# A change to a kernel

A Trainium2 kernel in raw Bass for eight cores. Each change is traced through the code before it is run; then its result is given, and at the end why.

## The inputs

From the reference program:

~~~python
D_MODEL = 1024
BATCH = 1
SEQ = 1024
DEPTH = 1
N_META = 16
HEAD_DIM = 64
CONV_WIDTH = D_MODEL // 4
CONV_HEADS = CONV_WIDTH // HEAD_DIM
CONV_K = 3
POOL_WIDTH = D_MODEL // 4
POOL_WINDOWS = (2, 4, 8, 16)
N_POOL_GROUPS = len(POOL_WINDOWS)
PG = POOL_WIDTH // N_POOL_GROUPS
ATTN_WIDTH = D_MODEL // 2
ATTN_HEADS = ATTN_WIDTH // HEAD_DIM
MIX_WIDTH = CONV_WIDTH + POOL_WIDTH + ATTN_WIDTH
IN_WIDTH = 3 * CONV_WIDTH + POOL_WIDTH + 3 * ATTN_WIDTH
D_FF = 4 * D_MODEL
Q_BLOCK = 128
EPS = 1e-6
SPLITS = (CONV_WIDTH, 2 * CONV_WIDTH, 3 * CONV_WIDTH,
          3 * CONV_WIDTH + POOL_WIDTH,
          3 * CONV_WIDTH + POOL_WIDTH + ATTN_WIDTH,
          3 * CONV_WIDTH + POOL_WIDTH + 2 * ATTN_WIDTH)
kernel_name = "hybrid_conv_pool_stickbreak_trunk"
_drawn_inputs = setup_inputs
def setup_inputs(seed: int = 0) -> dict:
    key = jax.random.key(seed)
    ks = jax.random.split(key, 12)
    f32 = jnp.float32
    nrm = lambda k, s: jax.random.normal(k, s, f32)
    return {
        "x": nrm(ks[0], (BATCH, SEQ, D_MODEL)),
        "meta_tokens": nrm(ks[1], (N_META, D_MODEL)),
        "g_mix": 1.0 + 0.02 * nrm(ks[2], (DEPTH, D_MODEL)),
        "w_in": nrm(ks[3], (DEPTH, D_MODEL, IN_WIDTH)) * D_MODEL ** -0.5,
        "w_conv": nrm(ks[4], (DEPTH, CONV_K, CONV_WIDTH)) * CONV_K ** -0.5,
        "w_pool": nrm(ks[5], (DEPTH, N_POOL_GROUPS, PG, PG)) * PG ** -0.5,
        "pool_scale": 1.0 + 0.02 * nrm(ks[6], (DEPTH, POOL_WIDTH)),
        "w_out": nrm(ks[7], (DEPTH, MIX_WIDTH, D_MODEL)) * MIX_WIDTH ** -0.5,
        "g_mlp": 1.0 + 0.02 * nrm(ks[8], (DEPTH, D_MODEL)),
        "w_up": nrm(ks[9], (DEPTH, D_MODEL, D_FF)) * D_MODEL ** -0.5,
        "w_down": nrm(ks[10], (DEPTH, D_FF, D_MODEL)) * D_FF ** -0.5,
        "g_final": 1.0 + 0.02 * nrm(ks[11], (D_MODEL,)),
    }
def setup_inputs(seed=0):
    import zlib
    import numpy as np
    out = dict(_drawn_inputs(seed))
    spreads = {}
    factors = {'meta_tokens': 2.744,
     'g_mix': 2.988,
     'pool_scale': 31.506,
     'g_mlp': 13.403,
     'g_final': 7.973}
    for name, (base, spread) in spreads.items():
        noise = np.random.default_rng([zlib.crc32(name.encode()), seed]).standard_normal(out[name].shape)
        drawn = base * np.exp(spread * noise) if base else spread * noise
        out[name] = __import__('jax').numpy.asarray(drawn.astype(out[name].dtype))
    for name, factor in factors.items():
        out[name] = (out[name] * factor).astype(out[name].dtype)
    return out
~~~

## The kernel

This version passes the check below. Parts that the changes do not touch are left out, as marked.

~~~python
from contextlib import ExitStack
import concourse.bass as bass
from concourse import mybir
F32 = mybir.dt.float32
F32R = mybir.dt.float32r
BF16 = mybir.dt.bfloat16
ALU = mybir.AluOpType
AXIS = mybir.AxisListType
ACT = mybir.ActivationFunctionType
P = 128
BANK = 512
EPS = 1e-6
CORES = 8
D, SEQ, N_META, D_FF = 1024, 1024, 16, 4096
HD, CONV, POOL, ATTN = 64, 256, 256, 512
WINDOWS = (2, 4, 8, 16)
MASKED = -float(2 ** 40)
KT = D // P
LP = N_META + SEQ
NB = SEQ // P
OWN = P // NB
HALO = 2 * OWN
PAIRS = ATTN // P
PW = 2 * P
Z_BANKS = (2, 3, 4, 7)
Z_RING = len(Z_BANKS)
Y_BANK = 5
OUT_BANKS = (6, 1)
UP_BANKS = (0, 7, 2)
TURN_BANKS = (3, 4)
H_BANKS = (3, 2, 4, 5)
SUM_BANKS = (5, 6)
V_CHUNKS = 4
Q_AT = V_CHUNKS
POOL_AT = Q_AT + PAIRS
K_AT = POOL_AT + 2
CONV_UNITS = [("cc", 0), ("cx", 0), ("cb", 0), ("cc", 1), ("cx", 1), ("cb", 1)]
CONV_AT = K_AT + PAIRS
OUT_AT = CONV_AT + len(CONV_UNITS)
DEEP_AT = OUT_AT + 3
MLP_AT = OUT_AT + KT
FG = D_FF // BANK
MLP = [("up", f, j) for j0 in (0, 2) for f in (0, 1) for j in (j0, j0 + 1)] + [("up", 2, j) for j in range(4)]
# ... lines 44 to 46 left out
CHUNKS = MLP_AT + len(MLP)
CW = 1024
WHOLE_KEYS = 3
K_SPLIT = N_META + P * WHOLE_KEYS
Q_WHOLE = PW - 2 * OWN * WHOLE_KEYS
HEAD_X = 272
HEAD_G = BANK + HEAD_X
HEAD_W = HEAD_G + D // P
ROW_RING = 4
ROW_OWN, ROW_META, ROWS = NB, NB + 1, NB + 2
G_MIX, G_MLP, SCALE, TAPS, NVEC = 0, 8, 16, 18, 24
def chunk_of(kind, f, j):
    return MLP_AT + MLP.index((kind, f, j))
def trunk(nc, head_in, xt, x_rows, vecs, w_pool, g_final, w_all, out):
    cursor = [-(-nc.sbuf_base // 64) * 64]
    def region(size):
        start = cursor[0]
        cursor[0] += -(-size // 32) * 32
        return start
    def at(name, shape, dt, offset):
        return nc.alloc_sbuf_tensor_at(name, shape, dt, offset=offset)
    XT = region(2 * KT * LP * 4)
    VR = region((NB + 1) * ATTN * 4)
    KR = region(2 * PAIRS * LP * 4)
    QR = region(2 * PAIRS * PW * 4)
    AR = region(2 * V_CHUNKS * CW * 4)
    RB = region(LP * 4)
    KF = region(2 * K_SPLIT * 4)
    RING = region(3 * 2 * CW * 4)
    RAW = region(4 * CW * 4)
    HI_LO = 2 * CW * 4
    RING_B = 3
    RING_C = 7
    FEAT = XT + RING_C * HI_LO
    xt_hl = at("xt_hl", [P, 2, KT, LP], F32R, XT)
# ... lines 82 to 86 left out
    KHALF = 2 * LP * 4
    x_pack = at("x_pack", [P, 2, KT, P], F32R, KR + 2 * KHALF)
    META_LO = 32
    x_meta = at("x_meta", [P, KT, META_LO + N_META], F32R, KR)
    v_meta = at("v_meta", [P, ATTN], F32, KR + 2048)
    diag_hi = at("diag_hi", [P, LP], F32R, KR + 4096)
    diag_lo = at("diag_lo", [P, LP], F32R, KR + 4096 + LP * 4)
    k_hl = [at(f"k_hl{p}", [P, 2, K_SPLIT], F32R, KR + p * KHALF) for p in range(PAIRS)]
    k_tail = [at(f"k_tail{p}", [P, LP - K_SPLIT], F32, KR + p * KHALF + 2 * K_SPLIT * 4) for p in range(PAIRS)]
    Q_AT_END = KR + 3 * KHALF + 2 * K_SPLIT * 4 + (LP - K_SPLIT) * 4
    q_tail = at("q_tail", [P, PAIRS, Q_WHOLE], F32, Q_AT_END)
    q_hi = at("q_hi", [P, PAIRS, PW], F32R, QR)
    q_lo = at("q_lo", [P, PAIRS, PW], F32R, QR + PAIRS * PW * 4)
    r_row = at("r_row", [P, LP], F32, RB)
    x_tok = at("x_tok", [P, D], F32, RB)
    kf = at("kf", [P, 2, K_SPLIT], F32, KF)
    ones = at("ones", [P, P], F32, KF)
# ... lines 104 to 112 left out
    later = at("later", [P, 2, 2, PW], F32, o + 20480)
# ... lines 114 to 121 left out
    g_final_b = at("g_final_b", [P, D], F32, o + 24576)
    o_sum = at("o_sum", [P, D], F32, o + 28672)
    h = at("h", [P, D], F32, VR)
    junk = at("junk", [P, D], F32, VR + 4096)
    o_buf = at("o_buf", [P, D], F32, VR + 8192)
    o_gain = at("o_gain", [P, D], F32, VR + 12288)
    o = KR + 2 * KHALF + 2 * KT * P * 4
    un = at("un", [P, NB, HALO], F32, o)
    win_a = at("win_a", [P, NB, HALO], F32, o + 1024)
    win_b = at("win_b", [P, NB, HALO], F32, o + 2048)
    pooled = at("pooled", [P, 2, P], F32, o + 3072)
    o = KR + 3 * CW * 4
    cc = at("cc", [P, NB, OWN + 2], F32, o)
    prod = at("prod", [P, NB, OWN + 2], F32, o + 576)
    r_sq = at("r_sq", [P, NB, OWN + 2], F32, o + 1152)
    conv = at("conv", [P, NB, OWN], F32, o + 1728)
# ... lines 138 to 144 left out
    raw = [at(f"raw{i}", [P, CW], F32, RAW + i * 4096) for i in range(4)]
    raw += [at(f"raw{i}", [P, CW], F32, KR + (i - 4) * 4096) for i in range(4, 7)]
    raw += [at(f"raw{i}", [P, CW], F32, KR + 2 * KHALF + (i - 7) * 4096) for i in range(7, 11)]
    EXTRA = region(3 * CW * 4)
# ... lines 149 to 151 left out
    RING_DEEP = len(ring_deep)
    def const(name, shape, dt):
        n = 1
        for s in shape[1:]:
            n *= s
        return at(name, shape, dt, region(n * (2 if dt == BF16 else 4)))
# ... lines 158 to 163 left out
    mixed = const("mixed", [P, 4, P], F32)
# ... lines 165 to 170 left out
    H_SPLITS = range(MLP_AT, MLP_AT + 6)
    RAW_AT = DEEP_AT + 1
    RAW_RING = (11, 12, 13, 14, 0, 1, 2, 3)
    RAW_DEEP = (4, 5, 6, 11, 12, 13, 14, 0, 1, 2, 7, 8, 9, 10, 3)
    def raw_slot(n):
        if n < POOL_AT:
            return n % 4
        return RAW_RING[(n - POOL_AT) % len(RAW_RING)] if n < RAW_AT else RAW_DEEP[(n - RAW_AT) % len(RAW_DEEP)]
    def raw_before(n):
        return max((i for i in range(n) if raw_slot(i) == raw_slot(n)), default=None)
    def loaded(n):
        return 16 * sum(raw_slot(i) == raw_slot(n) for i in range(n + 1))
    def parts(n):
        if n < V_CHUNKS:
            return tuple(w[:, 2 * n:2 * n + 2, :].rearrange("p k n -> p (k n)") for w in (wv_hi, wv_lo))
        hi, lo = ring_b[n % RING_B] if n < DEEP_AT else ring_deep[(n - DEEP_AT) % RING_DEEP]
        return hi[:], lo[:]
    K_CUTS = [(0, K_SPLIT), (K_SPLIT, 320), (K_SPLIT + 320, 320)]
    ROW_CUTS = [(5, N_META, BANK), (6, N_META + BANK, BANK), (7, 0, N_META)]
    K_UNITS = [("k", p, c) for p in range(PAIRS) for c in range(3)]
    UNITS = [("pool", 0), ("pool", 1)] + K_UNITS[:2] + [("map", 0)] + K_UNITS[2:] + CONV_UNITS
    UNIT_ATTN = UNITS.index(("k", 2, 0))
    UNIT_CONV = UNITS.index(("cc", 0))
    X_PARTS = [(0, 0, HEAD_X), (0, HEAD_X, 256), (0, HEAD_X + 256, LP - HEAD_X - 256)] + [(k, 0, LP) for k in range(1, KT)]
    FIRST = sum(k == 0 for k, _, _ in X_PARTS)
    WARM_STEPS = 10
    def value_raw(k):
        return head[:, 0:ATTN] if k == 0 else raw[k // 2][:, (k % 2) * ATTN:(k % 2 + 1) * ATTN]
    def x_part(i):
        k, c0, w = X_PARTS[i]
        return head[:, ATTN:ATTN + w] if i == 0 else x_raw[:, k, c0:c0 + w]
    def x_gain(k):
        return head[:, HEAD_G + k:HEAD_G + k + 1]
    TILES = [(7, 6, 5), (4,), (3,), (2,), (1,), (0,), (-1,)]
    NT = len(TILES)
    SLOTS = 2 * NT
    WHOLE_TILES = range(NT, 10)
    def split(t):
        return t not in WHOLE_TILES
    def splits_to(t):
        return sum(split(i) for i in range(t + 1))
    def carries_to(t):
        return sum(split(i) and i % NT > 0 for i in range(t + 1))
    def first(b):
        return max(b, 0)
    def width(b):
        return PW - 2 * OWN * first(b)
    def rows(b):
        return P if b >= 0 else N_META
    def keys(b):
        return slice(N_META + P * b, N_META + P * (b + 1)) if b >= 0 else slice(0, N_META)
    def offset(t, b):
        return sum(2 * width(i) for i in TILES[t % NT] if i > b)
    def cols(t):
        return sum(2 * width(i) for i in TILES[t % NT])
    def trows(t):
        return rows(TILES[t % NT][-1])
    def piece(view, t, b, a):
        o = offset(t, b) + a * width(b)
        return view[0:rows(b), o:o + width(b)]
    def both(view, t, b):
        o = offset(t, b)
        return view[0:rows(b), o:o + 2 * width(b)].rearrange("p (a n) -> p a n", a=2)
    STEPS = [(u, k) for u in range(UNIT_ATTN, len(UNITS)) for k in range(KT)]
    SHARES = {-1: 12, 0: 12, 1: 12, 2: 12, 3: 8, 4: 8, 5: 8, 6: 8, 7: 8, 8: 8}
    OUT_SLOTS = {0: 10, 1: 11, 2: 12, 3: 13}
    def steps_in(s):
        begin = sum(n for i, n in SHARES.items() if i < s)
        return STEPS[begin:begin + SHARES.get(s, 0)]
    def units_in(s):
        return [u for u, k in steps_in(s) if k == KT - 1]
    def out_in(s):
        return [k for k, i in OUT_SLOTS.items() if i == s]
    def chunk_unit(u):
        kind, i = UNITS[u][:2]
        return {"pool": POOL_AT, "k": K_AT}[kind] + i if kind in ("pool", "k") else CONV_AT + u - UNIT_CONV
    def halved(u):
        return UNITS[u][0] == "k" and UNITS[u][2] == 0
    def k_rank(u):
        return sum(halved(i) for i in range(u))
    def last_unit(n):
        return max(u for u in range(len(UNITS)) if UNITS[u][0] != "map" and chunk_unit(u) == n)
    def splits_after(u):
        return [n for n in range(POOL_AT + RING_B, DEEP_AT) if last_unit(n - RING_B) == u]
    EARLY_SPLITS = {11: (0, 1), 12: (2, 3), 13: (4,)}
    def splits_in(s):
        return ([n for u in units_in(s - 1) for n in splits_after(u)] + [DEEP_AT + i for i in EARLY_SPLITS.get(s, ())])
    SPLITS = list(range(Q_AT, POOL_AT + RING_B)) + [n for u in range(UNIT_ATTN) for n in splits_after(u)]
    SPLITS += [n for s in range(SLOTS) for n in splits_in(s)] + list(range(H_SPLITS[0], CHUNKS))
    assert sorted(SPLITS) == list(range(Q_AT, CHUNKS))
    def split_rank(n):
        return SPLITS.index(n) + 1
    def quarter(i):
        return slice((i % 2) * PW, (i % 2 + 1) * PW)
    AHEAD = 4
    LAST_TURN = chunk_of("up", FG - 1, 3) + AHEAD + 4
    UP_END = {chunk_of("up", f, 3): f for f in range(FG)}
    with ExitStack() as ctx:
        psum = ctx.enter_context(nc.psum_tensor("psum", [P, 8, BANK], F32))
        def sem(name):
            return ctx.enter_context(nc.semaphore(name))
# ... lines 272 to 274 left out
        head_loaded, wv_first_made, packed, zeros_made = sem("head_loaded"), sem("wv_first_made"), sem("packed"), sem("zeros_made")
        raw_loaded = [sem(f"raw_loaded{i}") for i in range(len(raw))]
        wv_hi_done, wv_lo_done = sem("wv_hi_done"), sem("wv_lo_done")
        consts_made, tri_made, dve_step, pool_step = sem("consts_made"), sem("tri_made"), sem("dve_step"), sem("pool_step")
        hi_done, lo_done, out_used, mlp_used = sem("hi_done"), sem("lo_done"), sem("out_used"), sem("mlp_used")
        x_hi_done, x_lo_done, sq_made, sq_zero = sem("x_hi_done"), sem("x_lo_done"), sem("sq_made"), sem("sq_zero")
        row_loaded = [sem(f"row_loaded{i}") for i in range(ROW_RING)]
        ms_ready, sd_ready, diag_made, row_ready, r_ready = (
            sem("ms_ready"), sem("sd_ready"), sem("diag_made"), sem("row_ready"), sem("r_ready"))
        r_tok_made, v_meta_made = sem("r_tok_made"), sem("v_meta_made")
        v_ready, v_saved = sem("v_ready"), sem("v_saved")
        q_part, q_saved, q_turned, q_hi_made, q_lo_made, q_tail_made = (
            sem("q_part"), sem("q_saved"), sem("q_turned"), sem("q_hi_made"), sem("q_lo_made"), sem("q_tail_made"))
        proj_ready, proj_free, k_hi_made, k_lo_made = sem("proj_ready"), sem("proj_free"), sem("k_hi_made"), sem("k_lo_made")
# ... lines 289 to 291 left out
        later_zero, later_added, sp_hi_made = sem("later_zero"), sem("later_added"), sem("sp_hi_made")
# ... lines 293 to 302 left out
        o_made = [sem("o_made0"), sem("o_made1")]
        def used(n):
            if n < POOL_AT:
                return q_part, n - Q_AT + 1
            if n < OUT_AT:
                return proj_ready, last_unit(n) + 1
            if n < MLP_AT - 2:
                return out_used, n - OUT_AT + 1
            if n < MLP_AT:
                return part_ready, 2
            kind, f, j = MLP[n - MLP_AT]
            if kind == "up" and j == 3:
                return up_ready, f + 1
            return mlp_used, sum(MLP[i][0] == "down" or MLP[i][2] < 3 for i in range(n - MLP_AT + 1))
        block = ctx.enter_context(nc.Block())
        @block.sync
        def _(sp_eng):
            def load_chunk(n):
                before = raw_before(n)
                if before is not None and before < V_CHUNKS:
                    sp_eng.wait_ge(wv_lo_done, 2 * before + 2)
                elif before is not None:
                    sp_eng.wait_ge(lo_done, split_rank(before))
                elif raw_slot(n) == 14:
                    sp_eng.wait_ge(v_ready, NB + 1)
                elif 4 <= raw_slot(n) < 11:
                    sp_eng.wait_ge(z_ready, NT if raw_slot(n) < 7 else SLOTS)
                sp_eng.dma_start(raw[raw_slot(n)][:], w_all[n]).then_inc(raw_loaded[raw_slot(n)], 16)
            def load_x(i):
                k, c0, w = X_PARTS[i]
                sp_eng.dma_start(x_raw[:, k, c0:c0 + w], xt[:, k, c0:c0 + w]).then_inc(x_loaded[i], 16)
            def load_row(i):
                if i >= ROW_RING:
                    sp_eng.wait_ge(sq_made, i - ROW_RING + 1)
                n = N_META if i == ROW_META else P
                sp_eng.dma_start(row[i % ROW_RING][0:n, :], x_rows[i, 0:n, :]).then_inc(row_loaded[i % ROW_RING], 16)
            sp_eng.dma_start(head[:], head_in).then_inc(head_loaded, 16)
            for i in range(1, FIRST):
                load_x(i)
            sp_eng.dma_start(raw[0][:, ATTN:CW], w_all[0, :, ATTN:CW]).then_inc(raw_loaded[0], 16)
            sp_eng.wait_ge(head_loaded, 16)
            load_x(FIRST)
            for j in range(1, V_CHUNKS):
                load_chunk(j)
                load_x(FIRST + 2 * j - 1)
                load_x(FIRST + 2 * j)
            sp_eng.dma_start(vec[:], vecs).then_inc(vec_loaded, 16)
            sp_eng.wait_ge(consts_made, 1)
            for g in range(len(WINDOWS)):
# ... lines 352 to 366 left out
            for n in range(2):
                sp_eng.wait_ge(o_made[n], 1)
                sp_eng.dma_start(out[:, n * BANK:(n + 1) * BANK], o_buf[:, n * BANK:(n + 1) * BANK]).then_inc(stored, 16)
            sp_eng.wait_ge(stored, 32)
        @block.gpsimd
        def _(pool):
            steps = [0]
            def link(ins):
                steps[0] += 1
                ins.then_inc(pool_step, 1)
                pool.wait_ge(pool_step, steps[0])
            nc.gpsimd.memset(pool_w[:], 0.0).then_inc(consts_made, 1)
            link(nc.gpsimd.memset(ones[:], 1.0))
            for eye in (ident, ident_bf):
# ... lines 381 to 387 left out
            link(nc.gpsimd.memset(neg_f[:], -1.0))
            nc.gpsimd.affine_select(out=neg_f[:], in_=neg_f[:], compare_op=ALU.is_gt, fill=0.0, base=1,
                                    pattern=[[-1, P]], channel_multiplier=1).then_inc(consts_made, 1)
            pool.wait_ge(wv_lo_done, 1)
            for q in (q_hi, q_lo):
                nc.gpsimd.memset(q[:].bitcast(F32), 0.0).then_inc(consts_made, 1)
            pool.wait_ge(x_lo_done, len(X_PARTS))
            nc.gpsimd.memset(q_tail[:], 0.0).then_inc(consts_made, 1)
            def split_k(u):
                _, p, c = UNITS[u]
                c0, w = K_CUTS[c]
                pool.wait_ge(k_hi_made, k_rank(u) + 1)
                nc.gpsimd.tensor_tensor(k_hl[p][:, 1, c0:c0 + w], kf[:, k_rank(u) % 2, 0:w], k_hl[p][:, 0, c0:c0 + w].bitcast(F32),
                                        ALU.subtract).then_inc(k_lo_made, 1)
            pool.wait_ge(v_ready, NB + 1)
            nc.gpsimd.memset(later[:], 0.0).then_inc(later_zero, 1)
            for u in range(UNIT_ATTN):
                if halved(u):
                    split_k(u)
            for u in units_in(-1):
                if halved(u):
                    split_k(u)
            def add_later(t):
                g, n = t // NT, t % NT
                for i, b in enumerate(TILES[n]):
# ... lines 413 to 416 left out
                    if i == 0:
                        if t == NT:
                            pool.wait_ge(s_ready, NT)
                            nc.gpsimd.memset(later[:], 0.0).then_inc(later_zero, 1)
                        pool.wait_ge(later_zero, g + 1)
                        pool.wait_ge(sp_made, t + 1)
                        if n:
                            pool.wait_ge(later_added, g * (NT - 1) + n)
                            pool.wait_ge(s_ready, t)
                            pool.wait_ge(l_lo_made, min(t, NT) - 1)
                    else:
                        pool.wait_ge(pool_step, steps[0])
                    old = later[:, n % 2 if i == 0 else (n + 1) % 2, :, o:PW]
                    ins = nc.gpsimd.tensor_tensor(later[:, (n + 1) % 2, :, o:PW], old, src, ALU.add)
# ... lines 431 to 442 left out
        def _(act):
            def split_hi(n):
                act.wait_ge(raw_loaded[raw_slot(n)], loaded(n))
                if n >= DEEP_AT + RING_C:
                    act.wait_ge(*used(n - RING_DEEP))
                elif n >= DEEP_AT:
                    act.wait_ge(proj_ready, len(UNITS))
                elif n >= Q_AT + RING_B:
                    act.wait_ge(*used(n - RING_B))
                nc.scalar.activation(parts(n)[0], raw[raw_slot(n)][:], ACT.Copy).then_inc(hi_done, 1)
            def square(i):
                n = N_META if i == ROW_META else P
                col = 0 if i == ROW_META else i + 1
                act.wait_ge(row_loaded[i % ROW_RING], 16 * (i // ROW_RING + 1))
                act.wait_ge(sq_zero, 1)
                v = row[i % ROW_RING][0:n, :]
                nc.scalar.activation(v, v, ACT.Square, accum_out=r_tok[0:n, col:col + 1]).then_inc(sq_made, 1)
            nc.scalar.preload_act_table_set("sqrt_and_others")
            for k in range(KT):
                if k == 1 or k and k % 2 == 0:
                    act.wait_ge(raw_loaded[raw_slot(k // 2)], loaded(k // 2))
                if k >= 1:
                    nc.scalar.activation(wv_hi[:, k, :], value_raw(k), ACT.Copy).then_inc(wv_hi_done, 1)
                for i, (kk, c0, w) in enumerate(X_PARTS):
                    if kk != k:
                        continue
                    act.wait_ge(head_loaded if i == 0 else x_loaded[i], 16)
                    nc.scalar.activation(xt_hl[:, 0, k, c0:c0 + w], x_part(i), ACT.Copy, scale=x_gain(k)).then_inc(x_hi_done, 1)
            for i in range(ROW_RING):
                square(i)
# ... lines 473 to 482 left out
            def save_v(b, n):
                act.wait_ge(v_ready, n + 1)
                nc.scalar.activation(v_all[:, b + 1, :], psum[:, b, :], ACT.Copy, scale=r_tok[:, b + 1:b + 2]).then_inc(v_saved, 1)
# ... lines 486 to 498 left out
            def k_high(u):
                _, p, c = UNITS[u]
                c0, w = K_CUTS[c]
                act.wait_ge(proj_free, u + 1)
                nc.scalar.activation(k_hl[p][:, 0, c0:c0 + w], kf[:, k_rank(u) % 2, 0:w], ACT.Copy).then_inc(k_hi_made, 1)
            def queries_hi():
                act.wait_ge(q_turned, 1)
                act.wait_ge(consts_made, 11)
                for j in range(2):
                    r = slice(HD * j, HD * (j + 1))
                    nc.scalar.activation(q_tail[r, :, :].rearrange("p a (b t) -> p a b t", t=2 * OWN)[..., j * OWN:(j + 1) * OWN],
                                         psum[r, 4, :].rearrange("p (a b t) -> p a b t", a=PAIRS, b=NB)[:, :, WHOLE_KEYS:, :],
                                         ACT.Copy, scale=HD ** -0.5).then_inc(q_tail_made, 1)
                    nc.scalar.activation(q_hi[r, :, :].rearrange("p a (b t) -> p (a b) t", b=NB)[:, :, j * OWN:(j + 1) * OWN],
                                         psum[r, 4, :].rearrange("p (b t) -> p b t", t=OWN), ACT.Copy,
                                         scale=HD ** -0.5).then_inc(q_hi_made, 1)
# ... lines 515 to 540 left out
            def weights(t):
                act.wait_ge(s_ready, t + 1)
                if t >= 2:
                    act.wait_ge(a_used, t - 1)
                r, w = trows(t), cols(t)
                src, dst = psum[0:r, Z_BANKS[t % Z_RING], 0:w], a_buf[0:r, t % 2, 0:w]
                nc.scalar.activation(dst, src, ACT.Exp).then_inc(a_made, 1)
            def features_hi(g):
                act.wait_ge(a_used, NT * (g + 1))
                if g == 0:
                    act.wait_ge(z_ready, NT)
                else:
                    act.wait_ge(proj_ready, len(UNITS))
                for j in range(2):
                    r = slice(HD * j, HD * (j + 1))
                    dst = feat_attn[g][r, 0].rearrange("p a (b t) -> p (a b) t", b=NB)
                    src = psum[r, Y_BANK, :].rearrange("p (b t) -> p b t", t=2 * OWN)[:, :, j * OWN:(j + 1) * OWN]
                    nc.scalar.activation(dst, src, ACT.Copy).then_inc(y_hi_made, 1)
# ... lines 559 to 572 left out
            def turned_hi(i):
                act.wait_ge(hf_made, i + 1)
                nc.scalar.activation(ht_hi[:, 2 * i:2 * i + 2, :].rearrange("p k t -> p (k t)"), hf[:, i // 2, quarter(i)],
                                     ACT.Copy).then_inc(ht_hi_made, 1)
            def mt_high(f):
                act.wait_ge(m_turned, f + 1)
                if f >= 2:
                    act.wait_ge(*used(chunk_of("down", f - 2, 3)))
                nc.scalar.activation(mt_hi[:, f % 2, :], psum[:, TURN_BANKS[f % 2], :], ACT.Copy).then_inc(mt_hi_made, 1)
# ... lines 582 to 619 left out
        def _(dve):
            steps = [0]
            def link(ins):
                steps[0] += 1
                ins.then_inc(dve_step, 1)
                dve.wait_ge(dve_step, steps[0])
            def split_lo(n):
                hi, lo = parts(n)
                dve.wait_ge(hi_done, split_rank(n))
                nc.vector.tensor_tensor(lo, raw[raw_slot(n)][:], hi.bitcast(F32), ALU.subtract).then_inc(lo_done, 1)
            nc.vector.memset(r_tok[:], 0.0).then_inc(sq_zero, 1)
            nc.vector.memset(zeros_bf[:], 0.0).then_inc(zeros_made, 1)
            dve.wait_ge(head_loaded, 16)
            nc.vector.tensor_copy(wv_hi[:, 0, :], value_raw(0)).then_inc(wv_first_made, 1)
            for k in range(KT):
# ... lines 635 to 639 left out
                for i, (kk, c0, w) in enumerate(X_PARTS):
# ... lines 641 to 643 left out
                    nc.vector.scalar_tensor_tensor(xt_hl[:, 1, k, c0:c0 + w], x_part(i), x_gain(k), xt_hl[:, 0, k, c0:c0 + w].bitcast(F32),
                                                   ALU.mult, ALU.subtract).then_inc(x_lo_done, 1)
            dve.wait_ge(consts_made, 2)
            nc.vector.tensor_scalar(neg_one[:], ones[:], -1.0, None, ALU.mult).then_inc(tri_made, 1)
            nc.vector.tensor_copy(ones_r[:], ones[:])
            dve.wait_ge(x_lo_done, len(X_PARTS))
            for x in range(2):
                src = xt_hl[:, x, :, N_META:LP].rearrange("p k (b t) -> p k b t", t=P)[..., P - OWN:P]
                nc.vector.tensor_copy(x_pack[:, x].rearrange("p k (b t) -> p k b t", t=OWN), src.bitcast(F32)).then_inc(packed, 1)
            for x, c in ((0, slice(0, META_LO)), (1, slice(META_LO, META_LO + N_META))):
                src = xt_hl[:, x, :, 0:c.stop - c.start]
                nc.vector.tensor_copy(x_meta[:, :, c], src.bitcast(F32)).then_inc(packed, 1)
            dve.wait_ge(consts_made, 8)
            nc.vector.tensor_copy(neg_tri[:], neg_f[:]).then_inc(tri_made, 1)
            dve.wait_ge(vec_loaded, 16)
            def own(n):
                return r_row[:, N_META:LP].rearrange("p (b t) -> p b t", t=P)[:, :, P - n:P]
            def unit_psum(u, n):
                return psum[:, u % 2, 0:NB * n].rearrange("p (b t) -> p b t", b=NB)
            split_lo(Q_AT)
            dve.wait_ge(sq_made, ROWS)
            nc.vector.tensor_scalar(r_tok[:], r_tok[:], 1.0 / D, EPS, ALU.mult, ALU.add).then_inc(ms_ready, 1)
            dve.wait_ge(sd_ready, 1)
            nc.vector.reciprocal(r_tok[:], r_tok[:]).then_inc(r_tok_made, 1)
# ... lines 668 to 670 left out
            for r, d in ((r_tok_hi, diag_hi), (r_tok_lo, diag_lo)):
                nc.vector.tensor_tensor(d[:, N_META:LP].rearrange("p (b t) -> p b t", t=P),
                                        r[:, 1:NB + 1].bitcast(F32).unsqueeze(2).broadcast_to([P, NB, P]),
                                        ident[:].unsqueeze(1).broadcast_to([P, NB, P]), ALU.mult).then_inc(diag_made, 1)
                nc.vector.tensor_scalar(d[0:N_META, 0:N_META], ident[0:N_META, 0:N_META], r[0:N_META, 0:1].bitcast(F32), None,
                                        ALU.mult).then_inc(diag_made, 1)
            for n in (Q_AT + 1, Q_AT + 2):
                split_lo(n)
# ... lines 679 to 688 left out
            def save_k(u):
                _, p, c = UNITS[u]
                c0, w = K_CUTS[c]
                dve.wait_ge(proj_ready, u + 1)
                if halved(u):
                    if k_rank(u) >= 2:
                        dve.wait_ge(k_lo_made, k_rank(u) - 1)
                    dst = kf[:, k_rank(u) % 2, 0:w]
                else:
                    dst = k_tail[p][:, c0 - K_SPLIT:c0 - K_SPLIT + w]
                nc.vector.tensor_tensor(dst, psum[:, u % 2, 0:w], r_row[:, c0:c0 + w], ALU.mult).then_inc(proj_free, 1)
            def queries_lo():
                for j in range(2):
                    r = slice(HD * j, HD * (j + 1))
                    hi, lo = (q[r, :, :].rearrange("p a (b t) -> p (a b) t", b=NB)[:, :, j * OWN:(j + 1) * OWN]
                              for q in (q_hi, q_lo))
                    dve.wait_ge(q_hi_made, j + 1)
                    nc.vector.scalar_tensor_tensor(lo, psum[r, 4, :].rearrange("p (b t) -> p b t", t=OWN), HD ** -0.5,
                                                   hi.bitcast(F32), ALU.mult, ALU.subtract).then_inc(q_lo_made, 1)
            def mix_pool(u, j):
                link(nc.vector.tensor_tensor(un[:], unit_psum(u, HALO), own(HALO), ALU.mult))
                nc.vector.sem_inc(proj_free, 1)
                H = HALO
# ... lines 712 to 718 left out
                    ins = nc.vector.scalar_tensor_tensor(
                        pooled[r, j, :].rearrange("p (b t) -> p b t", b=NB), sums[r, :, OWN:H], 1.0 / WINDOWS[2 * j + i],
                        un[r, :, OWN:H], ALU.mult, ALU.subtract)
                    link(ins)
                nc.vector.sem_inc(pooled_made, 1)
            def mix_conv(u, kind, j):
                n = OWN if kind == "cb" else OWN + 2
                both = psum[:, u % 2, 0:2 * NB * n].rearrange("p (s b t) -> p b t s", s=2, b=NB)
                if (kind, j) == ("cc", 0):
                    dve.wait_ge(z_ready, NT)
                    link(nc.vector.tensor_tensor(r_sq[:], own(OWN + 2), own(OWN + 2), ALU.mult))
                dst = {"cc": cc, "cx": prod, "cb": mixed[:, j, :].rearrange("p (b t) -> p b t", b=NB)}[kind]
                link(nc.vector.tensor_reduce(dst[:], both, AXIS.X, ALU.add))
                nc.vector.sem_inc(proj_free, 1)
                if kind == "cc":
                    link(nc.vector.tensor_tensor(cc[:], cc[:], r_sq[:], ALU.mult))
                elif kind == "cx":
                    link(nc.vector.tensor_tensor(prod[:], prod[:], cc[:], ALU.mult))
                else:
                    link(nc.vector.tensor_tensor(dst, dst, conv[:], ALU.mult))
            def convolve(j):
                w = [vec[:, TAPS + 3 * j + i:TAPS + 3 * j + i + 1] for i in range(3)]
                link(nc.vector.tensor_scalar(conv[:], prod[:, :, 0:OWN], w[0], None, ALU.mult))
                for i in (1, 2):
                    link(nc.vector.scalar_tensor_tensor(conv[:], prod[:, :, i:i + OWN], w[i], conv[:], ALU.mult, ALU.add))
                link(nc.vector.tensor_tensor(conv[:], conv[:], own(OWN), ALU.mult))
            def save_mixer(u):
                kind, j = UNITS[u]
                dve.wait_ge(proj_ready, u + 1)
                if kind == "map":
                    for j in range(2):
                        link(nc.vector.tensor_scalar(mixed[:, 2 + j, :], psum[:, u % 2, j * P:(j + 1) * P],
                                                     vec[:, SCALE + j:SCALE + j + 1], None, ALU.mult))
                    nc.vector.sem_inc(proj_free, 1)
                elif kind == "pool":
                    mix_pool(u, j)
                else:
                    mix_conv(u, kind, j)
            def split_mixed():
                dve.wait_ge(proj_ready, len(UNITS))
                link(nc.vector.tensor_copy(feat_mixed[:, 0], mixed[:]))
                nc.vector.tensor_tensor(feat_mixed[:, 1], mixed[:], feat_mixed[:, 0].bitcast(F32),
                                        ALU.subtract).then_inc(mixed_split, 1)
# ... lines 762 to 795 left out
            def features_lo(g):
                for j in range(2):
                    r = slice(HD * j, HD * (j + 1))
                    hi = feat_attn[g][r, 0].rearrange("p a (b t) -> p (a b) t", b=NB)
                    lo = feat_attn[g][r, 1].rearrange("p a (b t) -> p (a b) t", b=NB)
                    src = psum[r, Y_BANK, :].rearrange("p (b t) -> p b t", t=2 * OWN)[:, :, j * OWN:(j + 1) * OWN]
                    dve.wait_ge(y_hi_made, 2 * g + j + 1)
                    nc.vector.tensor_tensor(lo, src, hi.bitcast(F32), ALU.subtract).then_inc(y_lo_made, 1)
# ... lines 804 to 822 left out
            def add_h(i):
                c = slice(i * PW, (i + 1) * PW)
                dve.wait_ge(part_ready, i // 2 + 1)
                nc.vector.tensor_tensor(h[:, c], psum[:, OUT_BANKS[i // 2], quarter(i)], x_tok[:, c], ALU.add).then_inc(h_added, 1)
            def gain_h(i):
                g = vec[:, G_MLP + 2 * i:G_MLP + 2 * i + 2].unsqueeze(2).broadcast_to([P, 2, P])
                dve.wait_ge(h_turned, i + 1)
                nc.vector.tensor_tensor(hf[:, i // 2, quarter(i)].rearrange("p (k t) -> p k t", k=2),
                                        psum[:, H_BANKS[i], 0:PW].rearrange("p (k t) -> p k t", k=2), g,
                                        ALU.mult).then_inc(hf_made, 1)
            def turned_lo(i):
                hi = ht_hi[:, 2 * i:2 * i + 2, :].rearrange("p k t -> p (k t)")
                dve.wait_ge(ht_hi_made, i + 1)
                nc.vector.tensor_tensor(ht_lo[:, 2 * i:2 * i + 2, :].rearrange("p k t -> p (k t)"), hf[:, i // 2, quarter(i)],
                                        hi.bitcast(F32), ALU.subtract).then_inc(ht_lo_made, 1)
            def mt_low(f):
                dve.wait_ge(mt_hi_made, f + 1)
                nc.vector.tensor_tensor(mt_lo[:, f % 2, :], psum[:, TURN_BANKS[f % 2], :], mt_hi[:, f % 2, :].bitcast(F32),
                                        ALU.subtract).then_inc(mt_lo_made, 1)
# ... lines 842 to 879 left out
        def _(pe):
            def wait_chunk(n):
                pe.wait_ge(lo_done, split_rank(n))
            def value_step(b, bank, k):
                c, m = keys(b), rows(b)
                for i, (x, w) in enumerate(((0, wv_hi), (0, wv_lo), (1, wv_hi))):
                    ins = nc.tensor.matmul(psum[0:m, bank, :], xt_hl[:, x, k, c], w[:, k, :], start=(k == 0 and i == 0),
                                           stop=(k == KT - 1 and i == 2))
                if k == KT - 1:
                    ins.then_inc(v_ready, 1)
            def row_stats():
                pe.wait_ge(diag_made, 4)
                pe.wait_ge(v_saved, NB)
                for bank, c0, w in ROW_CUTS:
                    n = N_META if w == N_META else P
                    for i, d in enumerate((diag_hi, diag_lo)):
                        ins = nc.tensor.matmul(psum[:, bank, 0:w], ones_r[0:n, :], d[0:n, c0:c0 + w], start=(i == 0), stop=(i == 1))
                ins.then_inc(row_ready, 1)
# ... lines 898 to 918 left out
            def own_columns(x, n):
                return x[..., N_META:LP].rearrange("p s (b t) -> p s b t", t=P)[:, :, :, P - n:P]
            pe.wait_ge(v_saved, 4)
            def queries(j):
                n = Q_AT + j
                wait_chunk(n)
                hi, lo = parts(n)
                for k in (2 * j, 2 * j + 1):
                    c = slice((k % 2) * ATTN, (k % 2 + 1) * ATTN)
                    for i, (x, w) in enumerate(((0, hi), (0, lo), (1, hi))):
                        ins = nc.tensor.matmul(psum[:, 3, :], x_pack[:, x, k, :], w[:, c], start=(k == 0 and i == 0),
                                               stop=(k == KT - 1 and i == 2))
                ins.then_inc(q_part, 1)
            for j in range(PAIRS - 1):
                queries(j)
            row_stats()
            queries(PAIRS - 1)
            def turn_q():
                pe.wait_ge(q_saved, 1)
                pe.wait_ge(v_saved, 5)
                for p in range(PAIRS):
                    ins = nc.tensor.transpose(psum[:, 4, p * P:(p + 1) * P], q_tok[:, p * P:(p + 1) * P], ident[:])
                ins.then_inc(q_turned, 1)
            def project(u, k):
                if UNITS[u][0] == "map":
                    if k == 0:
                        pe.wait_ge(pooled_made, 2)
                        pe.wait_ge(map_loaded, 16 * len(WINDOWS))
                        pe.wait_ge(proj_free, u - 1)
                        for j in range(2):
                            ins = nc.tensor.matmul(psum[:, u % 2, j * P:(j + 1) * P], pool_w[:, j, :], pooled[:, j, :],
                                                   start=True, stop=True, skip_group_check=True)
                        ins.then_inc(proj_ready, 1)
                    return
                kind, n = UNITS[u][0], chunk_unit(u)
                if k == 0:
                    wait_chunk(n)
                    if u >= 2:
                        pe.wait_ge(proj_free, u - 1)
                    else:
                        pe.wait_ge(v_saved, u + 1)
                hi, lo = (w[:, k * P:(k + 1) * P] for w in parts(n))
                if kind == "k":
                    c0, w = K_CUTS[UNITS[u][2]]
                    dst, x_hi, x_lo = psum[:, u % 2, 0:w], xt_hl[:, 0, k, c0:c0 + w], xt_hl[:, 1, k, c0:c0 + w]
                    passes = ((hi, x_hi), (hi, x_lo), (lo, x_hi))
                elif kind == "pool":
                    x = own_columns(xt_hl[:, :, k, :], HALO)
                    dst = psum[:, u % 2, 0:NB * HALO]
                    passes = ((hi, x[:, 0]), (hi, x[:, 1]), (lo, x[:, 0]))
                else:
                    t = OWN if kind == "cb" else OWN + 2
                    x, n_hi = own_columns(xt_hl[:, :, k, :], t), NB * t
                    nc.tensor.matmul(psum[:, u % 2, 0:2 * n_hi], hi, x, start=(k == 0), stop=(k == KT - 1), skip_group_check=True)
                    ins = nc.tensor.matmul(psum[:, u % 2, 0:n_hi], lo, x[:, 0], start=False, stop=(k == KT - 1),
                                           skip_group_check=True)
                    passes = ()
                for i, (w, x) in enumerate(passes):
                    ins = nc.tensor.matmul(dst, w, x, start=(k == 0 and i == 0), stop=(k == KT - 1 and i == len(passes) - 1))
                if k == KT - 1:
                    ins.then_inc(proj_ready, 1)
            def logits(t):
                g, bank = t // NT, Z_BANKS[t % Z_RING]
# ... lines 982 to 1101 left out
            def turn_h(i):
                pe.wait_ge(h_added, i + 1)
                pe.wait_ge(a_made, SLOTS)
                for k in range(2):
                    c = i * PW + k * P
                    ins = nc.tensor.transpose(psum[:, H_BANKS[i], k * P:(k + 1) * P], h[:, c:c + P], ident[:])
                ins.then_inc(h_turned, 1)
            def up(f, j):
                n = chunk_of("up", f, j)
                wait_chunk(n)
                pe.wait_ge(ht_lo_made, j + 1)
                if j == 0 and f >= 3:
                    pe.wait_ge(relu_made, f - 2)
                hi, lo = parts(n)
                for k in range(2):
                    for i, (x, w) in enumerate(((ht_hi, hi), (ht_hi, lo), (ht_lo, hi))):
                        ins = nc.tensor.matmul(psum[:, UP_BANKS[f % 3], :], x[:, 2 * j + k, :], w[:, k * BANK:(k + 1) * BANK],
                                               start=(j == 0 and k == 0 and i == 0), stop=(j == 3 and k == 1 and i == 2))
                ins.then_inc(up_ready if j == 3 else mlp_used, 1)
            def turn_m(f):
                pe.wait_ge(m_squared, f + 1)
                if f >= 2:
                    pe.wait_ge(mt_lo_made, f - 1)
                else:
                    pe.wait_ge(ht_lo_made, 2 * f + 2)
                for k in range(4):
                    ins = nc.tensor.transpose(psum[:, TURN_BANKS[f % 2], k * P:(k + 1) * P], m_buf[:, f % 2, k * P:(k + 1) * P], ident[:])
                ins.then_inc(m_turned, 1)
# ... lines 1130 to 1168 left out
def program(nc):
    def array(name, shape, kind="ExternalInput"):
        return nc.dram_tensor(name, shape, F32, kind=kind).ap()
    trunk(nc, array("head", [P, HEAD_W]), array("xt", [P, KT, LP]), array("x_rows", [ROWS, P, D]), array("vecs", [P, NVEC]),
          array("w_pool", [len(WINDOWS), HD, HD]), array("g_final", [D]), array("w_all", [CHUNKS, P, CW]),
          array("out", [P, D], "ExternalOutput"))
    return nc
# ... lines 1176 to 1179 left out
    def tiles(w):
        return np.asarray(w).reshape(-1, P, w.shape[-1]).transpose(1, 0, 2)
    def flat(w):
        return np.ascontiguousarray(w).reshape(P, CW)
# ... lines 1184 to 1187 left out
    for kind, j in [("pool", 0), ("pool", 1)] + [("k", p) for p in range(PAIRS)] + CONV_UNITS:
        chunks.append(flat(win[:, :, col[kind] + j * P:col[kind] + (j + 1) * P]))
    chunks += [flat(wout[:, k, :]) for k in range(KT)]
    for kind, f, j in MLP:
# ... lines 1192 to 1223 left out
~~~

## The check

Each version is built for the chip and then run in the instruction-level simulator with its race detector on. The run must end, and the outputs must be finite and agree with the reference within bounds. A version can fail by a data race, a semaphore race, a deadlock, NaN or inf, wrong values, a read of memory that it has not written, or a refusal by the build. The simulator fills memory that was never written with NaN and refuses most reads of bytes that still belong to an earlier tile.

## Change 1, to the kernel above

~~~diff
--- before.py
+++ after.py
@@ -93,8 +93,10 @@
     diag_lo = at("diag_lo", [P, LP], F32R, KR + 4096 + LP * 4)
     k_hl = [at(f"k_hl{p}", [P, 2, K_SPLIT], F32R, KR + p * KHALF) for p in range(PAIRS)]
     k_tail = [at(f"k_tail{p}", [P, LP - K_SPLIT], F32, KR + p * KHALF + 2 * K_SPLIT * 4) for p in range(PAIRS)]
-    Q_AT_END = KR + 3 * KHALF + 2 * K_SPLIT * 4 + (LP - K_SPLIT) * 4
-    q_tail = at("q_tail", [P, PAIRS, Q_WHOLE], F32, Q_AT_END)
+    K_END = 2 * K_SPLIT * 4 + (LP - K_SPLIT) * 4
+    q_tail = at("q_tail", [P, PAIRS, Q_WHOLE], F32, KR + 2 * KHALF + K_END)
+    OWN_X = NB * (OWN + 2)
+    x_own = [at("x_own0", [P, KT // 2, OWN_X], F32, KR + 3 * KHALF + K_END), at("x_own1", [P, KT // 2, OWN_X], F32, region(KT // 2 * OWN_X * 4))]
     q_hi = at("q_hi", [P, PAIRS, PW], F32R, QR)
     q_lo = at("q_lo", [P, PAIRS, PW], F32R, QR + PAIRS * PW * 4)
     r_row = at("r_row", [P, LP], F32, RB)
@@ -204,7 +206,7 @@
     TILES = [(7, 6, 5), (4,), (3,), (2,), (1,), (0,), (-1,)]
     NT = len(TILES)
     SLOTS = 2 * NT
-    WHOLE_TILES = range(NT, 10)
+    WHOLE_TILES = range(NT, 7)
     def split(t):
         return t not in WHOLE_TILES
     def splits_to(t):
@@ -250,14 +252,18 @@
         return sum(halved(i) for i in range(u))
     def last_unit(n):
         return max(u for u in range(len(UNITS)) if UNITS[u][0] != "map" and chunk_unit(u) == n)
+    def whole(n):
+        return CONV_AT <= n < OUT_AT
+    def ring_turn(n):
+        return n - RING_B - (len(CONV_UNITS) if n >= OUT_AT else 0)
     def splits_after(u):
-        return [n for n in range(POOL_AT + RING_B, DEEP_AT) if last_unit(n - RING_B) == u]
-    EARLY_SPLITS = {11: (0, 1), 12: (2, 3), 13: (4,)}
+        return [n for n in range(POOL_AT + RING_B, CONV_AT) if last_unit(ring_turn(n)) == u]
+    EARLY_SPLITS = {2: (-3,), 3: (-2,), 5: (-1,), 11: (0, 1), 12: (2, 3), 13: (4,)}
     def splits_in(s):
         return ([n for u in units_in(s - 1) for n in splits_after(u)] + [DEEP_AT + i for i in EARLY_SPLITS.get(s, ())])
     SPLITS = list(range(Q_AT, POOL_AT + RING_B)) + [n for u in range(UNIT_ATTN) for n in splits_after(u)]
     SPLITS += [n for s in range(SLOTS) for n in splits_in(s)] + list(range(H_SPLITS[0], CHUNKS))
-    assert sorted(SPLITS) == list(range(Q_AT, CHUNKS))
+    assert sorted(SPLITS) == [n for n in range(Q_AT, CHUNKS) if not whole(n)]
     def split_rank(n):
         return SPLITS.index(n) + 1
     def quarter(i):
@@ -278,6 +284,7 @@
         consts_made, tri_made, dve_step, pool_step = sem("consts_made"), sem("tri_made"), sem("dve_step"), sem("pool_step")
         hi_done, lo_done, out_used, mlp_used = sem("hi_done"), sem("lo_done"), sem("out_used"), sem("mlp_used")
         x_hi_done, x_lo_done, sq_made, sq_zero = sem("x_hi_done"), sem("x_lo_done"), sem("sq_made"), sem("sq_zero")
+        own_made = sem("own_made")
         row_loaded = [sem(f"row_loaded{i}") for i in range(ROW_RING)]
         ms_ready, sd_ready, diag_made, row_ready, r_ready = (
             sem("ms_ready"), sem("sd_ready"), sem("diag_made"), sem("row_ready"), sem("r_ready"))
@@ -321,6 +328,8 @@
                 before = raw_before(n)
                 if before is not None and before < V_CHUNKS:
                     sp_eng.wait_ge(wv_lo_done, 2 * before + 2)
+                elif before is not None and whole(before):
+                    sp_eng.wait_ge(*used(before))
                 elif before is not None:
                     sp_eng.wait_ge(lo_done, split_rank(before))
                 elif raw_slot(n) == 14:
@@ -391,16 +400,16 @@
             pool.wait_ge(wv_lo_done, 1)
             for q in (q_hi, q_lo):
                 nc.gpsimd.memset(q[:].bitcast(F32), 0.0).then_inc(consts_made, 1)
-            pool.wait_ge(x_lo_done, len(X_PARTS))
+            pool.wait_ge(q_part, PAIRS)
             nc.gpsimd.memset(q_tail[:], 0.0).then_inc(consts_made, 1)
+            pool.wait_ge(v_ready, NB + 1)
+            nc.gpsimd.memset(later[:], 0.0).then_inc(later_zero, 1)
             def split_k(u):
                 _, p, c = UNITS[u]
                 c0, w = K_CUTS[c]
                 pool.wait_ge(k_hi_made, k_rank(u) + 1)
                 nc.gpsimd.tensor_tensor(k_hl[p][:, 1, c0:c0 + w], kf[:, k_rank(u) % 2, 0:w], k_hl[p][:, 0, c0:c0 + w].bitcast(F32),
                                         ALU.subtract).then_inc(k_lo_made, 1)
-            pool.wait_ge(v_ready, NB + 1)
-            nc.gpsimd.memset(later[:], 0.0).then_inc(later_zero, 1)
             for u in range(UNIT_ATTN):
                 if halved(u):
                     split_k(u)
@@ -448,7 +457,7 @@
                 elif n >= DEEP_AT:
                     act.wait_ge(proj_ready, len(UNITS))
                 elif n >= Q_AT + RING_B:
-                    act.wait_ge(*used(n - RING_B))
+                    act.wait_ge(*used(ring_turn(n)))
                 nc.scalar.activation(parts(n)[0], raw[raw_slot(n)][:], ACT.Copy).then_inc(hi_done, 1)
             def square(i):
                 n = N_META if i == ROW_META else P
@@ -650,6 +659,10 @@
             for x in range(2):
                 src = xt_hl[:, x, :, N_META:LP].rearrange("p k (b t) -> p k b t", t=P)[..., P - OWN:P]
                 nc.vector.tensor_copy(x_pack[:, x].rearrange("p k (b t) -> p k b t", t=OWN), src.bitcast(F32)).then_inc(packed, 1)
+            for x, src in enumerate((xt_hl[:, :, :KT // 2, N_META:LP], xt_hl[:, :, KT // 2:, N_META:LP])):
+                src = src.bitcast(F32).rearrange("p x k (b t) -> p x k b t", t=P)[..., P - OWN - 2:P]
+                dst = x_own[x][:].rearrange("p k (b t) -> p k b t", t=OWN + 2)
+                nc.vector.tensor_tensor(dst, src[:, 0], src[:, 1], ALU.add).then_inc(own_made, 1)
             for x, c in ((0, slice(0, META_LO)), (1, slice(META_LO, META_LO + N_META))):
                 src = xt_hl[:, x, :, 0:c.stop - c.start]
                 nc.vector.tensor_copy(x_meta[:, :, c], src.bitcast(F32)).then_inc(packed, 1)
@@ -722,20 +735,17 @@
                     link(ins)
                 nc.vector.sem_inc(pooled_made, 1)
             def mix_conv(u, kind, j):
-                n = OWN if kind == "cb" else OWN + 2
-                both = psum[:, u % 2, 0:2 * NB * n].rearrange("p (s b t) -> p b t s", s=2, b=NB)
+                src = unit_psum(u, OWN + 2)
                 if (kind, j) == ("cc", 0):
                     dve.wait_ge(z_ready, NT)
                     link(nc.vector.tensor_tensor(r_sq[:], own(OWN + 2), own(OWN + 2), ALU.mult))
-                dst = {"cc": cc, "cx": prod, "cb": mixed[:, j, :].rearrange("p (b t) -> p b t", b=NB)}[kind]
-                link(nc.vector.tensor_reduce(dst[:], both, AXIS.X, ALU.add))
+                if kind == "cc":
+                    link(nc.vector.tensor_tensor(cc[:], src, r_sq[:], ALU.mult))
+                elif kind == "cx":
+                    link(nc.vector.tensor_tensor(prod[:], src, cc[:], ALU.mult))
+                else:
+                    link(nc.vector.tensor_tensor(mixed[:, j, :].rearrange("p (b t) -> p b t", b=NB), src[:, :, 2:], conv[:], ALU.mult))
                 nc.vector.sem_inc(proj_free, 1)
-                if kind == "cc":
-                    link(nc.vector.tensor_tensor(cc[:], cc[:], r_sq[:], ALU.mult))
-                elif kind == "cx":
-                    link(nc.vector.tensor_tensor(prod[:], prod[:], cc[:], ALU.mult))
-                else:
-                    link(nc.vector.tensor_tensor(dst, dst, conv[:], ALU.mult))
             def convolve(j):
                 w = [vec[:, TAPS + 3 * j + i:TAPS + 3 * j + i + 1] for i in range(3)]
                 link(nc.vector.tensor_scalar(conv[:], prod[:, :, 0:OWN], w[0], None, ALU.mult))
@@ -952,27 +962,30 @@
                     return
                 kind, n = UNITS[u][0], chunk_unit(u)
                 if k == 0:
-                    wait_chunk(n)
+                    if whole(n):
+                        pe.wait_ge(raw_loaded[raw_slot(n)], loaded(n))
+                        pe.wait_ge(own_made, 2)
+                    else:
+                        wait_chunk(n)
                     if u >= 2:
                         pe.wait_ge(proj_free, u - 1)
                     else:
                         pe.wait_ge(v_saved, u + 1)
+                if whole(n):
+                    ins = nc.tensor.matmul(psum[:, u % 2, 0:OWN_X], raw[raw_slot(n)][:, k * P:(k + 1) * P], x_own[k // (KT // 2)][:, k % (KT // 2), :],
+                                           start=(k == 0), stop=(k == KT - 1))
+                    if k == KT - 1:
+                        ins.then_inc(proj_ready, 1)
+                    return
                 hi, lo = (w[:, k * P:(k + 1) * P] for w in parts(n))
                 if kind == "k":
                     c0, w = K_CUTS[UNITS[u][2]]
                     dst, x_hi, x_lo = psum[:, u % 2, 0:w], xt_hl[:, 0, k, c0:c0 + w], xt_hl[:, 1, k, c0:c0 + w]
                     passes = ((hi, x_hi), (hi, x_lo), (lo, x_hi))
-                elif kind == "pool":
+                else:
                     x = own_columns(xt_hl[:, :, k, :], HALO)
                     dst = psum[:, u % 2, 0:NB * HALO]
                     passes = ((hi, x[:, 0]), (hi, x[:, 1]), (lo, x[:, 0]))
-                else:
-                    t = OWN if kind == "cb" else OWN + 2
-                    x, n_hi = own_columns(xt_hl[:, :, k, :], t), NB * t
-                    nc.tensor.matmul(psum[:, u % 2, 0:2 * n_hi], hi, x, start=(k == 0), stop=(k == KT - 1), skip_group_check=True)
-                    ins = nc.tensor.matmul(psum[:, u % 2, 0:n_hi], lo, x[:, 0], start=False, stop=(k == KT - 1),
-                                           skip_group_check=True)
-                    passes = ()
                 for i, (w, x) in enumerate(passes):
                     ins = nc.tensor.matmul(dst, w, x, start=(k == 0 and i == 0), stop=(k == KT - 1 and i == len(passes) - 1))
                 if k == KT - 1:
~~~

### Trace

1. Hunks in diff order.
 - Layout: moves `q_tail` and adds `x_own0` and `x_own1`.
 - `WHOLE_TILES` becomes `range(NT, 7)`.
 - The ring schedule gets `whole`, `ring_turn`, new `splits_after` bounds, `EARLY_SPLITS` and the assert.
 - `own_made` is a new semaphore.
 - `load_chunk` gets a wait on `used(before)`.
 - gpsimd: the `q_tail` memset waits on `q_part`; the `later` memset moves up.
 - `split_hi` uses `ring_turn`.
 - Vector: two adds fill `x_own`; `mix_conv` reads one PSUM block of 144 columns.
 - PE: conv units use one matmul per k, on `raw` and `x_own`.

2. Sizes. NB = 8, OWN = 16, HALO = 32, LP = 1040, K_SPLIT = 400. KHALF = 2·1040·4 = 8320, and `KR` holds 33280 bytes. `K_END` = 3200 + 2560 = 5760, so each quarter has 2560 spare bytes. `Q_WHOLE` = 256 − 96 = 160, so `q_tail` takes 4·160·4 = 2560 bytes. Relative to KR the old place was 30720..33280; the new one is 16640 + 5760 = 22400..24960. `x_own0` takes 4·144·4 = 2304 bytes, at 30720..33024.

3. What else lies under the new `q_tail`? `x_pack` is at 16640 with 2·8·128·4 = 8192 bytes, ending at 24832. The memset therefore has to follow the queries that read `x_pack`. `pool.wait_ge(q_part, PAIRS)` asks for 4, and the fourth `q_part` comes from the last matmul of `queries(3)`. PE matmuls complete in program order, so `x_pack` is dead by then.

4. The next buffer is `un`, at `o = KR + 2 * KHALF + 2 * KT * P * 4` = 24832, with 8·32·4 = 1024 bytes, so 24832..25856. `q_tail` ends at 24960. The two share 128 bytes: the 32 floats `q_tail[:, 3, 128:160]` and `un[:, 0, 0:32]`, on all partitions. At its old place `q_tail` began at 30720, past `pooled`, which ends at 28928. The overlap is new.

5. Are their lives disjoint through some wait? `un` is written by `link(nc.vector.tensor_tensor(un[:], unit_psum(u, HALO), own(HALO), ALU.mult))` for units 0 and 1, after `proj_ready` 1 and 2. It is read until the `pooled` writes of the same call. `q_tail` is written by the gpsimd memset after `q_part` 4, then by ACT in `queries_hi` after `q_turned` 1 and `consts_made` 11.
 The memset waits on nothing that the vector engine signals after `mix_pool`; `q_part` 4 precedes `project(0, 0)` on PE. In the other direction, `save_mixer` waits only on `proj_ready`. `project(0, ·)` waits on `wait_chunk` and `v_saved`, neither of which needs the `q_tail` memset. The printed waits order neither side.

6. Could a chain through ACT order them? `queries_hi` waits for `consts_made` 11, which counts the memset, and `queries_lo` waits on `q_hi_made`. If the vector queue runs `queries_lo` before `mix_pool`, the memset and the ACT writes precede `un`. But then `un` lands on finished query data of pair 3, block 7, including the zeros that separate the two heads, and nothing printed rewrites it. If `queries_lo` comes after, the memset and the `un` accesses are unordered. The calling order on vector and the place of `turn_q` on PE are in left-out lines. Both branches fail; the first because the simulator refuses the read of `q_tail` bytes that `un` has overwritten, the second by a race.

7. `x_own0` against `raw[10]`: that slot is 16640 + 3·4096 = 28928..33024, loaded after `z_ready` reaches SLOTS = 14. The conv units fill slots 3 to 8: 48 steps cover u = 9..14 in slots −1..2, then eight per slot. With four z banks, z tile 13 should reuse tile 9's bank, so it should come after slot 8. The exact place of `logits` is left out.

8. First write of `x_own`: both adds follow `dve.wait_ge(x_lo_done, len(X_PARTS))`, so every xt half exists. The matmul waits on `own_made` 2. The source windows are 18 wide, the last at columns 110..127 of each block; 8·18 = 144 matches `OWN_X`. `raw` and `x_own` are both F32, so the operands agree.

9. Ring schedule. POOL_AT = 8, K_AT = 10, CONV_AT = 14, OUT_AT = 20, DEEP_AT = 23. `ring_turn(20)` = 11, and 20 % 3 = 11 % 3 = 2. Likewise 21 follows 12 and 22 follows 13. Chunk 12's last unit is 11, ending in slot 0; chunk 13's is 14, ending in slot 2. Their successors are split in slots 3 and 5, late enough. The list covers 4..13, then 20 onward, as the assert demands.

10. Raw reuse: chunk 14 sits in slot 2, 15 in 3, 16..19 in 11..14. Chunk 22 reuses slot 2 and waits for `proj_ready` 16, reached in slot 3, before its split in slot 5. Chunk 27 reuses slot 11 after `proj_ready` 18. No circular wait appears.

11. `mix_conv`: `cc`, `cx` and `cb` each read PSUM once before `sem_inc(proj_free, 1)`, and `link` waits for that read to finish. The `cb` slice `src[:, :, 2:]` is 16 wide, matching `conv`. Each has one PSUM input.

12. `WHOLE_TILES` is now empty, so tiles 7 to 9 are split too. The users in `soft`, `softplus` and `suffix_sums` are left out; no finding rests there.

13. Forecast: failure from the 128 shared bytes of `q_tail` and `un`. Most likely the race detector meets the gpsimd memset, or the ACT write of `q_tail`, against vector's use of `un`. A refused read of the overwritten `q_tail` bytes is the second possibility, if unseen call order places `queries_lo` first.

Verdict before the run: it fails with a data race (chance of passing: 6 in 100).

### Result

The version failed with a data race.

~~~text
RaceCondition: Single-core race (core 0)
WRITE(un_103) without proper synchronization with prior op WRITE(q_tail_71) which is Pool instruction #21, but this WRITE is only synchronized with Pool instructions through #18.
Prior Instruction I-420 :  PL Memset wait:S[q_part]>=4 out=[dt.float32@q_tail_71_set:[[640, 128], [1, 640]]] mode=Const constant=0  update:S[consts_made]++1
Current Instruction I-1189 : DVE TensorTensor wait:S[proj_ready]>=1 out=[dt.float32@un_103_set:[[256, 128], [1, 256]]] in=[dt.float32@psum_set:[[4096, 128], [1, 256]], dt.float32@r_row_76_set+112:[[1040, 128], [128, 8], [1, 32]]] op=AluOpType.mult  update:S[dve_step]++1
~~~

## Trying a fix

Steps 4 and 5 found this fault: the prior WRITE is Pool instruction #21, the `q_tail` memset on `q_part` 4; DVE's `un` write on `proj_ready` 1 is synchronized only through Pool #18. Starting `un` at `KR + 3 * KHALF` removes the shared bytes without delaying either engine.

~~~diff
--- before.py
+++ after.py
@@ -128,5 +128,5 @@
     o_buf = at("o_buf", [P, D], F32, VR + 8192)
     o_gain = at("o_gain", [P, D], F32, VR + 12288)
-    o = KR + 2 * KHALF + 2 * KT * P * 4
+    o = KR + 3 * KHALF
     un = at("un", [P, NB, HALO], F32, o)
     win_a = at("win_a", [P, NB, HALO], F32, o + 1024)
~~~

The pool scratch moves up 128 bytes, to 24960..29056 from KR. It now starts where `q_tail` ends and stops before `x_own0` at 30720. It still overlaps `k_hl3`, `k_tail3` and the late `raw` slots; only `pooled` against `raw[10]` is a new pair, and that load waits for `z_ready` 14. No space is added. The remaining risk is a second fault hidden in left-out lines, such as the splitting of tiles 7 to 9 or `x_own0` against `raw[10]`. Chance of passing: 83 in 100.

The patched version passed the check.

The run confirms that the race between `q_tail` and `un` is gone and that no other fault shows; the patched version was not run on a chip. The patch cures the fault: the two buffers share no byte, no wait is added, and nothing of the change is given up. `pooled` now shares 128 bytes with `raw[10]`, 28928..29056 from KR, behind the wait for `z_ready` 14. No hunk was tested alone.

## Why change 1 failed

The deciding rule is that two accesses by different engines to shared bytes, at least one of them a write, need waits that order them; in the message both are writes. Before the change these two buffers needed none: `q_tail` stood at 30720..33280 from KR, beyond `pooled`, which ended at 28928.

A chip could be harmed too: the Trainium skill's architecture page says that engines run in parallel and that unsynced access to one memory is a real hazard. A late memset or a late `un` write could corrupt the other buffer (not run).

The trace in hindsight. Steps 4 and 5 decided it and hold: the shared bytes, then the absence of a wait.

Step 6 left open whether the vector queue runs `queries_lo` before `mix_pool`, because the calls stand in left-out lines. The message speaks for its second branch, the race: had `queries_lo` come first, its `q_hi_made` wait would have carried the wait for `consts_made` 11, which likely counts the memset, yet the `un` write knew Pool only through #18.

Step 7's place of `logits` and step 12's users of `WHOLE_TILES` also rested on left-out lines; the patched version keeps both changes and passes the check.

To carry over. When a change moves a buffer into spare bytes of a hand-laid region, add up start and end in bytes against every other buffer placed there by its own offset, and for each shared byte look for waits, direct or through other engines, that order every write of one buffer against the reads and writes of the other, and that let one buffer take the byte only when the other no longer needs what it holds there.
